# A change to a kernel

A Trainium2 kernel in Tile for eight cores. Each change is traced through the code before it is run; then its result is given, and at the end why.

## The inputs

From the reference program:

~~~python
D_MODEL = 1024
BATCH = 1
SEQ = 1024
DEPTH = 2
N_MIXERS = 2
N_RET_LAYERS = (DEPTH + N_MIXERS - 1) // N_MIXERS
N_NA_LAYERS = DEPTH // N_MIXERS
MIX_WIDTH = D_MODEL
MEM_LEN = 256
MEM_HEADS = 4
MEM_WIDTH = D_MODEL // 4
MEM_HEAD_DIM = MEM_WIDTH // MEM_HEADS
TOK_WIDTH = MIX_WIDTH - MEM_WIDTH
RET_HEADS = 6
RET_HEAD_DIM = TOK_WIDTH // RET_HEADS
RET_CHUNK = 128
RET_ROPE_BASE = 10000.0
GN_EPS = 1e-5
NA_HEADS = 12
NA_HEAD_DIM = TOK_WIDTH // NA_HEADS
GRID_W = 64
NA_WIN_R = 8
NA_WIN_C = 16
NA_QB = 16
NA_KB = 32
FFN_HIDDEN = ((8 * D_MODEL + 3 * 256 - 1) // (3 * 256)) * 256
EPS = 1e-6
kernel_name = "hybrid_retention_natten_memory_encoder"
_drawn_inputs = setup_float32
def setup_float32(seed: int = 0) -> dict:
    key = jax.random.key(0)
    ks = jax.random.split(key, 16)
    f32 = jnp.float32
    x = jax.random.normal(ks[0], (BATCH, SEQ, D_MODEL), f32)
    mem = jax.random.normal(ks[1], (BATCH, MEM_LEN, D_MODEL), f32)
    norm_g = 1.0 + 0.02 * jax.random.normal(ks[2], (DEPTH, 4, D_MODEL), f32)
    mem_norm_g = 1.0 + 0.02 * jax.random.normal(ks[3], (D_MODEL,), f32)
    mem_w_kv = jax.random.normal(ks[4], (D_MODEL, 2 * MEM_WIDTH), f32) * D_MODEL ** -0.5
    ret_w_in = jax.random.normal(ks[5], (N_RET_LAYERS, D_MODEL, 4 * TOK_WIDTH + MEM_WIDTH), f32) * D_MODEL ** -0.5
    ret_w_out = jax.random.normal(ks[6], (N_RET_LAYERS, MIX_WIDTH, D_MODEL), f32) * MIX_WIDTH ** -0.5
    ret_gn_g = 1.0 + 0.02 * jax.random.normal(ks[7], (N_RET_LAYERS, TOK_WIDTH), f32)
    ret_gn_b = 0.02 * jax.random.normal(ks[8], (N_RET_LAYERS, TOK_WIDTH), f32)
    base = jnp.log(-jnp.log(1.0 - 2.0 ** (-5.0 - jnp.arange(RET_HEADS, dtype=f32))))
    ret_decay = base[None, None, :] + 0.05 * jax.random.normal(ks[9], (N_RET_LAYERS, 2, RET_HEADS), f32)
    na_w_in = jax.random.normal(ks[10], (N_NA_LAYERS, D_MODEL, 3 * TOK_WIDTH + MEM_WIDTH), f32) * D_MODEL ** -0.5
    na_w_out = jax.random.normal(ks[11], (N_NA_LAYERS, MIX_WIDTH, D_MODEL), f32) * MIX_WIDTH ** -0.5
    na_rpb = 0.1 * jax.random.normal(ks[12], (N_NA_LAYERS, NA_HEADS, 2 * NA_WIN_R - 1, 2 * NA_WIN_C - 1), f32)
    ffn_w_in = jax.random.normal(ks[13], (DEPTH, D_MODEL, 2 * FFN_HIDDEN), f32) * D_MODEL ** -0.5
    ffn_w_out = jax.random.normal(ks[14], (DEPTH, FFN_HIDDEN, D_MODEL), f32) * FFN_HIDDEN ** -0.5
    return {"x": x, "mem": mem, "norm_g": norm_g, "mem_norm_g": mem_norm_g, "mem_w_kv": mem_w_kv,
            "ret_w_in": ret_w_in, "ret_w_out": ret_w_out, "ret_gn_g": ret_gn_g, "ret_gn_b": ret_gn_b,
            "ret_decay": ret_decay, "na_w_in": na_w_in, "na_w_out": na_w_out, "na_rpb": na_rpb,
            "ffn_w_in": ffn_w_in, "ffn_w_out": ffn_w_out}
def setup_float32(seed=0):
    import zlib
    import numpy as np
    out = dict(_drawn_inputs(seed))
    spreads = {}
    factors = {'mem_norm_g': 8.0, 'ret_gn_g': 12.435, 'ret_gn_b': 26.221, 'na_rpb': 25.409}
    for name, (base, spread) in spreads.items():
        noise = np.random.default_rng([zlib.crc32(name.encode()), seed]).standard_normal(out[name].shape)
        drawn = base * np.exp(spread * noise) if base else spread * noise
        out[name] = __import__('jax').numpy.asarray(drawn.astype(out[name].dtype))
    for name, factor in factors.items():
        out[name] = (out[name] * factor).astype(out[name].dtype)
    return out
def setup_inputs():
    return {k: jnp.asarray(v).astype(jnp.bfloat16) for k, v in setup_float32(0).items()}
~~~

## The kernel

This version passes the check below. Parts that the changes do not touch are left out, as marked.

~~~python
import numpy as np
import ml_dtypes
import concourse.bass as bass
from concourse import mybir
from concourse.libnrt import get_dma_mask_from_physical, logical_to_physical_core_id, PhysicalAddress
from concourse.kernels.custom_comms.operand import DstId, remote_transfer
from contextlib import ExitStack
ACT = mybir.ActivationFunctionType
ALU = mybir.AluOpType
AX = mybir.AxisListType
BF = mybir.dt.bfloat16
F32 = mybir.dt.float32
NEG = -1e30
GROUPS = [list(range(8))]
NCH = 11
SCALE = 128 ** -0.5
def input_shard_spec():
# ... lines 18 to 30 stand in the diff
    p = np.arange(128)
    pb = np.zeros((8, 128, 1536))
    pf = np.zeros((8, 128, 304))
    BIG = 3e38
    for r in range(8):
        P, s = r // 2, r % 2
        loc = [128 * s + p, 128 * (1 - s) + p]
        for t in range(2):
# ... lines 39 to 51 left out
        T = 256 * P + qpos
        for k in range(3):
            j = k if k < P else k + 1
            for h in range(3):
                row = k * 3 + h
                if j < P:
                    pf[r, row, 12:268] = T - (256 * j + 255)
                    pf[r, row, 268 + h] = 1
# ... lines 60 to 71 stand in the diff
                    rs = min(max(qr - 4, 0), 8)
                    col = 274 + t * 10 + e
                    if rs <= kr < rs + 8:
                        pf[r, 32 * par + kr - qr + 7, col] = 1.0
                    else:
                        pf[r, 32 * par + 15, col] = NEG
                    pf[r, 32 * par + 16, col] = NEG
    ident = np.eye(128)
    rbase = np.zeros((128, 6, 2, 128))
# ... lines 81 to 85 left out
    shared = np.concatenate([ident, rbase.reshape(128, 1536)], axis=1)
    band = np.zeros((64, 64, 2, 64))
# ... lines 88 to 99 left out
def kernel(tc, ins, outs):
# ... lines 101 to 107 left out
    V, S, G, P = nc.vector, nc.scalar, nc.gpsimd, nc.tensor
    pid = nc.partition_id()
    sd = pid % 2
    with ExitStack() as es:
        const = es.enter_context(tc.tile_pool(name="const", bufs=1))
        wpool = es.enter_context(tc.tile_pool(name="wpool", bufs=1))
        ffw = es.enter_context(tc.tile_pool(name="ffw", bufs=3))
        act = es.enter_context(tc.tile_pool(name="act", bufs=1))
        work = es.enter_context(tc.tile_pool(name="work", bufs=2))
        small = es.enter_context(tc.tile_pool(name="small", bufs=3))
        psa = es.enter_context(tc.tile_pool(name="psa", bufs=4, space=bass.MemoryType.PSUM))
        psx = {}
        def open_ps(name, bufs):
            if psx:
                psx["cm"].__exit__(None, None, None)
            psx["cm"] = tc.tile_pool(name=name, bufs=bufs, space=bass.MemoryType.PSUM)
            psx["pool"] = psx["cm"].__enter__()
        open_ps("psb", 4)
        def bank(name="bk"):
            return psa.tile([128, 512], F32, name=name, tag="a")
        def bank2(name="bk2"):
            return psx["pool"].tile([128, 512], F32, name=name, tag="b")
        def trp(name="tr", pool=None):
            return (pool or psx["pool"]).tile([128, 1024], BF, name=name, tag="a" if pool else "b")
        def gate(dma, after):
# ... lines 133 to 152 stand in the diff
            allowed = [get_dma_mask_from_physical(phys(r), phys(q)) for q in peers]
            far = [i for i, m in enumerate(allowed) if m != 0xFFFF]
            near = [i for i, m in enumerate(allowed) if m == 0xFFFF]
            res = [0] * len(peers)
            pool = 0xFFFF
            for grp, lim in ((far, allowed[far[0]] if far else 0), (near, 0xFFFF)):
                if grp:
                    bits = [k for k in range(16) if (pool & lim) >> k & 1]
                    n = len(bits) // len(grp)
                    for x, i in enumerate(grp):
                        res[i] = sum(1 << k for k in bits[x * n:(x + 1) * n])
                        pool &= ~res[i]
            return res
        def send(plan, sem, acquire):
            for arm in tc.SwitchCoreId([mybir.EngineType.Pool], n=128):
                lg = arm.logical
                r = lg % 8
                def phys(q):
                    return logical_to_physical_core_id(lg - r + q, arm.pa.node_id, trn_type="TRN2")
                def masked(x):
                    todo = plan(x)
                    return list(zip(todo, masks(x, [t[0] for t in todo], phys)))
                trs = []
                for (q, src, dst), m in masked(r):
                    pa = PhysicalAddress.from_phys(phys(q))
                    trs.append(remote_transfer(dst_ids=[DstId(rid=pa.rid, pnc=pa.pnc)], dma_engine_mask=m,
                                               remote_sem=sem.sem, src=src, dst=dst))
                cc.remote_dma_fused(trs)
                inc = sum(bin(m).count("1") for x in range(8) for (d, _, _), m in masked(x) if d == r)
                cc.wait_inc(sem, inc, acquire=acquire)
        def swap(src, dst, sem):
            send(lambda r: [(r ^ 1, src, dst)], sem, [dst])
        dma = nc.sync.dma_start
        xb = work.tile([128, 1024], BF, name="xb", tag="xc")
# ... lines 187 to 189 left out
        ident = sh[:]
# ... lines 191 to 205 left out
        wk, _ = load_w(w0, "k", 768)
# ... lines 207 to 213 left out
        wv, _ = load_w(w0, "v", 1536)
        late1, late2 = [], []
        late1.append(dma(out=pb[:, 512:1536], in_=pb_d[bass.ds(pid * 128, 128), 512:1536]))
# ... lines 217 to 220 left out
        memt = work.tile([128, 2, 1024], BF, name="memt", tag="f4k")
        late1.append(dma(out=memt[:], in_=ins["mem"][0].rearrange("(t p) d -> p t d", p=128)))
        gr_mem = work.tile([128, 1024], BF, name="gr", tag="gr", bufs=1)
        late1.append(dma(out=gr_mem[:], in_=ins["mem_norm_g"][:].partition_broadcast(128)))
        gng = const.tile([128, 384], BF, name="gng")
        gnb = const.tile([128, 384], BF, name="gnb")
        late1.append(dma(out=gng[:], in_=ins["ret_gn_g"][0, colsl(0, 384)].partition_broadcast(128)))
        late1.append(dma(out=gnb[:], in_=ins["ret_gn_b"][0, colsl(0, 384)].partition_broadcast(128)))
# ... lines 229 to 231 left out
        wm, d = load_w(w0, "m", 3072, 128)
        late2.append(d)
        rpd = work.tile([64, 6, 2, 128], BF, name="rpd", tag="f4k")
        late2.append(dma(out=rpd[:].rearrange("p h v x -> p (h v x)"), in_=sh_d[0:64, 128:1664]))
        for par in range(2):
            for v in range(2):
                o = 64 * v + 32 * par
                late2.append(dma(out=rpd[32 * par:32 * par + 15, :, v, o:o + 31], in_=ins["na_rpb"][0, colsl(0, 6)].rearrange("h r x -> r h x")))
        band = ffw.tile([128, 32, 128], BF, name="band", tag="wi")
        late2.append(dma(out=band[:].rearrange("a k q -> a (k q)"), in_=band_d[:, :]))
        def load_wout(w):
            t = wpool.tile([128, 4, 1024], BF, name="wo", tag="wo")
            ds = [dma(out=t[:, 0:3, :], in_=w[colsl(0, 384), :].rearrange("(k p) n -> p k n", p=128)),
                  dma(out=t[:, 3, :], in_=w[colsl(768, 128), :])]
            return t, ds
        wo, ds = load_wout(ins["ret_w_out"][0])
        late2 += ds
        pgs = [load_pg(0)]
        def load_win(l, g0, g1):
            win = ins["ffn_w_in"][l].rearrange("(k p) n -> p k n", p=128)
            gs, ds = [], []
            for gi in range(2 * g0, min(2 * g1, NCH), 2):
                n = min(2, NCH - gi) * 128
                t = ffw.tile([128, 8, 2, 256], BF, name="wi", tag="wi")
                for gu in range(2):
                    ds.append(dma(out=t[:, :, gu, 0:n], in_=win[:, :, bass.ds(sd * 1408 + gu * 2816 + gi * 128, n)]))
                gs.append(t)
            return gs, ds
        def load_wf(l):
            wf = wpool.tile([128, NCH, 1024], BF, name="wf", tag="wf")
            src = ins["ffn_w_out"][l][bass.ds(sd * 1408, 1408), :].rearrange("(c p) n -> p c n", p=128)
            return wf, lambda a, b: dma(out=wf[:, a:b, :], in_=src[:, a:b, :])
        neghalf = const.tile([128, 1], F32, name="neghalf")
        V.memset(neghalf[:], -0.5)
        warm = const.tile([128, 1], F32, name="warm")
        S.activation(warm[:], neghalf[:], ACT.Exp)
        def rstd(ss2, eps, v=None):
            v = v or small.tile([128, 1], F32, name="v", tag="rs_v")
            r = small.tile([128, 1], F32, name="r", tag="rs_r")
# ... lines 271 to 286 stand in the diff
            tok = xn[:, 0:512], xn[:, 512:1024]
            S.activation(tok[0], src[:, 0:512], ACT.Copy, scale=r[:])
            V.tensor_scalar(tok[1], src[:, 512:1024], r[:], None, op0=ALU.mult)
            for c in range(2):
                t = trp("nt%d" % c, psa)
                t2 = trp("nt2", psa) if c else t
                for k in range(4):
                    o = (k % 2 if c else k) * 128
                    P.transpose((t2 if k > 1 else t)[:, o:o + 128], tok[c][:, k * 128:(k + 1) * 128], ident)
                if c == 0:
                    done = V.tensor_tensor(dst[:, 0:4, :], t[:, 0:512].rearrange("p (k t) -> p k t", k=4),
                                           gT[:, gi * 16:gi * 16 + 4].unsqueeze(2).to_broadcast([128, 4, 128]), op=ALU.mult)
                else:
                    for k in range(2):
                        done = S.activation(dst[:, 4 + k, :], t[:, k * 128:(k + 1) * 128], ACT.Copy, scale=gT[:, gi * 16 + 4 + k:gi * 16 + 5 + k])
                    V.tensor_tensor(dst[:, 6:8, :], t2[:, 0:256].rearrange("p (k t) -> p k t", k=2),
                                    gT[:, gi * 16 + 6:gi * 16 + 8].unsqueeze(2).to_broadcast([128, 2, 128]), op=ALU.mult)
            return done
        h = act.tile([128, 1024], F32, name="h")
        aT = aTs[0]
        keep_warm(9)
        ss2 = sumsq(xb[:])
        gT = const.tile([128, 64], F32, name="gT")
        t = trp("gTp", psa)
        P.transpose(t[:, 0:64], grow[:], ident[0:64, 0:64])
        V.tensor_copy(gT[:], t[:, 0:64])
        msq = const.tile([128, 1], F32, name="msq")
        done = to_T(xb[:], rstd(ss2, 1e-6, msq), 0, aT[:, 0])
        keep_warm(5, done)
        swap(aT[:, 0], aT[:, 1], cc.sems[0])
        G.tensor_copy(h[:], xb[:])
        lg = const.tile([128, 6], F32, name="lg")
        gate(S.activation(lg[:], dec[:].rearrange("p d h -> p (d h)"), ACT.Exp), done)
        V.tensor_scalar(lg[:], lg[:], -1.0, None, op0=ALU.mult)
# ... lines 321 to 324 left out
        def proj_tok(aT, w, evac, tiles=(0, 1)):
# ... lines 326 to 336 left out
        raws = []
        def rope_evac(o):
            def evac(t, ps):
# ... lines 340 to 345 left out
                for (x, y) in ((0, 64), (64, 0)):
                    sn = pb[:, 256 + t * 128 + x:256 + t * 128 + x + 64].unsqueeze(1).to_broadcast([128, 3, 64])
                    V.tensor_tensor(b[:, :, x:x + 64], raw[:, :, y:y + 64], sn, op=ALU.mult)
                V.tensor_tensor(o[:, t], a[:], b[:], op=ALU.add)
            return evac
        def heads_T(src, name):
            o = act.tile([128, 3, 256], BF, name=name)
            for u in range(2):
                t = trp()
                for hh in range(3):
                    P.transpose(t[:, hh * 128:(hh + 1) * 128], src[:, u, hh, :], ident)
                S.copy(o[:, :, u * 128:(u + 1) * 128], t[:, 0:384].rearrange("p (h t) -> p h t", h=3))
# ... lines 358 to 361 left out
        def v_evac(t, ps):
            S.copy(vb[:, t].rearrange("p h d -> p (h d)"), ps)
            for d in range(2):
                (G if d else V).tensor_tensor(vfb[:, t, 3 * d:3 * d + 3, :], vb[:, t], kdec[:, t, 3 * d:3 * d + 3].unsqueeze(2).to_broadcast([128, 3, 128]), op=ALU.mult)
        proj_tok(aT, wk, rope_evac(kr))
        for d in late1:
            gate(d, raws[0])
        proj_tok(aT, wv, v_evac)
        lgs = small.tile([128, 6], F32, name="lgs")
        lsel = small.tile([128, 1], F32, name="lsel")
        V.tensor_tensor(lgs[:], lg[:], pf[:, 268:274], op=ALU.mult)
        V.tensor_reduce(lsel[:], lgs[:], axis=AX.X, op=ALU.add)
        c9 = const.tile([9, 256], BF, name="c9")
        S.activation(c9[:], pf[0:9, 12:268], ACT.Exp, scale=lsel[0:9, :])
        qj = act.tile([128, 3, 3, 256], BF, name="qj", tag="A")
        for j in range(3):
            for h0, n in ((0, 2), (2, 1)):
                b = bank2("cjp")
# ... lines 380 to 386 stand in the diff
            for hh in range(h0, h0 + n):
                for t in range(2):
                    P.matmul(b[:, (hh - h0) * 256:(hh - h0 + 1) * 256], lhsT=kr[:, t, hh, :], rhs=vfb[:, t, hh::3, :], start=(t == 0), stop=(t == 1))
            st_done = (V.tensor_copy if h0 else S.copy)(st[:, :, h0:h0 + n, :].rearrange("p d h e -> p h d e"), b[:, 0:n * 256].rearrange("p (h d e) -> p h d e", h=n, d=2))
        def state_plan(r):
            res = []
            for q in range(r % 2, 8, 2):
                if q != r:
                    slot = r // 2 if r < q else r // 2 - 1
                    res.append((q, st[:, 0 if q > r else 1].rearrange("p h e -> p (h e)"), rx[:, slot, :]))
            return res
        send(state_plan, cc.sems[1], [rx[:]])
        dmask = const.tile([128, 2, 3, 256], BF, name="dmask")
        for hh in range(3):
            t1 = work.tile([128, 2, 256], BF, name="t1", tag="f2k", bufs=3)
            t2 = work.tile([128, 2, 256], BF, name="t2", tag="f2k", bufs=3)
# ... lines 403 to 414 stand in the diff
        def g_evac(t, ps):
            gt = work.tile([128, 384], F32, name="gt", tag="f2k", bufs=3)
            S.activation(gt[:], ps, ACT.Tanh, scale=0.5)
            gs = work.tile([128, 384], BF, name="gs", tag="xb", bufs=3)
            V.scalar_tensor_tensor(gs[:], gt[:], 1.0, ps, op0=ALU.add, op1=ALU.mult)
            V.tensor_tensor(g1[:, t], gs[:], gng[:], op=ALU.mult)
            G.tensor_tensor(g2[:, t], gs[:], gnb[:], op=ALU.mult)
        for x in (gng, gnb):
            S.activation(x[:], x[:], ACT.Copy, scale=0.5)
        proj_tok(aT, wg, g_evac)
        qT = heads_T(qr, "qT")
        sT = act.tile([128, 2, 3, 256], BF, name="sT", tag="C")
        def scores(items, osl):
            b = bank2("sps")
            for i, (u, hh) in enumerate(items):
                P.matmul(b[:, i * 256:(i + 1) * 256], lhsT=kT[:, hh, u * 128:(u + 1) * 128], rhs=qT[:, hh, :], start=True, stop=True)
            V.scalar_tensor_tensor(osl(sT), b[:].rearrange("p (i t) -> p i t", i=2), SCALE, osl(dmask), op0=ALU.mult, op1=ALU.mult)
# ... lines 432 to 434 left out
        mT = work.tile([128, 2, 8, 128], BF, name="mT", tag="f4k")
        mk = act.tile([128, 256], BF, name="mk")
        mv = act.tile([128, 2, 128], BF, name="mv")
        def mem_T(t, r):
            xn = work.tile([128, 1024], BF, name="xn", tag="xn", bufs=2)
            for c in range(2):
                sl = slice(c * 512, (c + 1) * 512)
                xf = work.tile([128, 512], F32, name="xf", tag="f2k", bufs=3)
                S.activation(xf[:], memt[:, t, sl], ACT.Copy, scale=r[:])
                G.tensor_tensor(xn[:, sl], xf[:], gr_mem[:, sl], op=ALU.mult)
                b = trp("nt%d" % c)
                for k in range(4):
                    P.transpose(b[:, k * 128:(k + 1) * 128], xn[:, c * 512 + k * 128:c * 512 + (k + 1) * 128], ident)
# ... lines 448 to 458 left out
        def mem_attention(aT, wm, dst):
            mq = act.tile([128, 2, 256], BF, name="mq", tag="mq")
            V.memset(mq[:], 0.0)
            def evac(c, ps):
                for o in range(2):
                    S.activation(mq[64 * o:64 * o + 64, o, :], ps[64 * o:64 * o + 64, :], ACT.Copy, scale=0.125)
            proj_T(aT, wm, 1, evac)
            yield
            ps, ris = [], []
            for t in (1, 0):
                sc = bank("msc")
                for hh in range(2):
                    P.matmul(sc[:, hh * 256:(hh + 1) * 256], lhsT=mq[:, hh, t * 128:(t + 1) * 128], rhs=mk[:], start=True, stop=True)
                mx = small.tile([128, 2], F32, name="mx", tag="mx")
                V.tensor_reduce(mx[:], sc[:].rearrange("p (h m) -> p h m", h=2), axis=AX.X, op=ALU.max, negate=True)
                p = work.tile([128, 2, 256], BF, name="mp", tag="xa", bufs=3)
                sm = small.tile([128, 2], F32, name="sm", tag="sm")
                for i in range(2):
                    S.activation(p[:, i, :], sc[:, i * 256:(i + 1) * 256], ACT.Exp, bias=mx[:, i:i + 1], accum_out=sm[:, i:i + 1])
                ri = small.tile([128, 2], F32, name="ri", tag="ri")
                V.reciprocal(ri[:], sm[:])
                ps.append(p)
                ris.append(ri)
            yield
            for t in (1, 0):
                p, ri = ps[1 - t], ris[1 - t]
                t_ = trp(pool=psa)
                for i in range(2):
                    for c in range(2):
                        o = (i * 2 + c) * 128
                        P.transpose(t_[:, o:o + 128], p[:, i, c * 128:(c + 1) * 128], ident)
                pT = work.tile([128, 512], BF, name="mpT", tag="xb", bufs=3)
                V.tensor_copy(pT[:], t_[:, 0:512])
# ... lines 492 to 501 stand in the diff
        bflat = bias[:].rearrange("p h e k -> p (h e) k")
        def bias_rows():
            gate(V.tensor_copy(oneh[:], pf[0:64, 274:294]), raws[2])
            b = bank("rselp")
            for hh in range(6):
                for v in range(2):
                    P.matmul(b[:, v * 120 + hh * 20:v * 120 + (hh + 1) * 20], lhsT=rpd[:, hh, v, :], rhs=oneh[:], start=True, stop=True)
            S.copy(rsel[:].rearrange("p v h e -> p (v h e)"), b[:, 0:240])
        def bias_cols(g0, g1, after=None):
            for kg in range(4 * g0, 4 * g1, 4):
                b = bank2("bps")
                for u in range(4):
                    kc = kg + u
                    m = P.matmul(b[:, u * 120:(u + 1) * 120], lhsT=band[:, kc % 32, :], rhs=rsel[:, kc // 32].rearrange("p h e -> p (h e)"), start=True, stop=True)
                    if after is not None:
                        gate(m, after)
                (V.tensor_copy if kg // 4 % 2 else S.copy)(bflat[:, :, kg:kg + 4], b[:, 0:480].rearrange("p (k n) -> p n k", k=4))
        yn = act.tile([128, 2, 512], BF, name="yn", tag="O")
        def ret_out(t):
            yp = bank2("yp")
            for hh in range(3):
                o = hh * 128
                for u in range(2):
                    P.matmul(yp[:, o:o + 128], lhsT=sT[:, u, hh, t * 128:(t + 1) * 128], rhs=vb[:, u, hh, :], start=(u == 0), stop=False)
                for j in range(3):
                    P.matmul(yp[:, o:o + 128], lhsT=qj[:, j, hh, t * 128:(t + 1) * 128], rhs=rx[:, j, hh * 128:(hh + 1) * 128], start=False, stop=(j == 2))
# ... lines 528 to 535 left out
            V.tensor_scalar(ve[:], mv3[:, :, 1], 1e-5, None, op0=ALU.add)
            G.tensor_tensor(rs3[:], ve[:], neghalf[:].to_broadcast([128, 3]), op=ALU.pow)
            return yp, mv3, rs3
        def ret_gate(t, yp, mv3, rs3):
            nb3 = small.tile([128, 3], F32, name="nb3", tag="nb3")
            V.scalar_tensor_tensor(nb3[:], mv3[:, :, 0], -1.0, rs3[:], op0=ALU.mult, op1=ALU.mult)
            for i in range(3):
                S.activation(yn[:, t, i * 128:(i + 1) * 128], yp[:, i * 128:(i + 1) * 128], ACT.Identity, bias=nb3[:, i:i + 1], scale=rs3[:, i:i + 1])
            V.tensor_tensor(yn[:, t, 0:384], yn[:, t, 0:384], g1[:, t], op=ALU.mult)
            V.tensor_tensor(yn[:, t, 0:384], yn[:, t, 0:384], g2[:, t], op=ALU.add)
        mem_T(0, mem_r[0])
        for j in range(3):
            V.tensor_tensor(qj[:, j], qj[:, j], qT[:], op=ALU.mult)
        y1 = ret_out(1)
        mem_T(1, mem_r[1])
        y0 = ret_out(0)
        mem_kv()
        ma = mem_attention(aT, wm, yn[:, :, 384:512])
# ... lines 554 to 556 left out
        next(ma)
        bias_cols(0, 4)
        ret_gate(0, *y0)
        bias_cols(4, 8)
        next(ma)
        def give(pss, i):
            sb = work.tile([128, 1024], BF, name="sb", tag="sb", bufs=1)
            S.copy(sb[:, 0:512], pss[0][:])
# ... lines 565 to 572 stand in the diff
            bz = small.tile([128, 2], F32, name="bz", tag="bz")
            zg = work.tile([128, 1024], F32, name="zg", tag="f4k")
            sls = [slice(0, 512), slice(512, 1024)]
            def ztimesh(c):
                junk = work.tile([128, 512], BF, name="junk", tag="junk", bufs=1)
                S.activation(junk[:], zg[:, sls[c]], ACT.Square, scale=1.0 / 32, accum_out=cz[:, c:c + 1])
                junk2 = work.tile([128, 512], BF, name="junk2", tag="junk2", bufs=1)
                V.tensor_tensor_reduce(junk2[:], zg[:, sls[c]], h[:, sls[c]], 2.0 / 1024, 0.0 if c == 0 else bz[:, 0:1], op0=ALU.mult, op1=ALU.add, accum_out=bz[:, c:c + 1])
            for c in range(2):
# ... lines 582 to 588 stand in the diff
                    ztimesh(0)
            if bf_out is not None:
                for c in range(2):
                    V.scalar_tensor_tensor(bf_out[:, sls[c]], zg[:, sls[c]], r[:], h[:, sls[c]], op0=ALU.mult, op1=ALU.add)
                return
            keep_warm(5, z)
            if not early0:
                ztimesh(0)
            ztimesh(1)
            u = small.tile([128, 1], F32, name="u1", tag="u1")
            V.tensor_scalar(u[:], cz[:, 0:1], cz[:, 1:2], r[:], op0=ALU.add, op1=ALU.mult)
            V.tensor_scalar(u[:], u[:], bz[:, 1:2], r[:], op0=ALU.add, op1=ALU.mult)
            uop = V.tensor_scalar(msq[:], u[:], msq[:], None, op0=ALU.add)
            keep_warm(3, uop)
            r2 = small.tile([128, 1], F32, name="r2", tag="rs_r")
            G.tensor_tensor(r2[:], msq[:], neghalf[:], op=ALU.pow)
            for c in range(2):
                hw = V.scalar_tensor_tensor(h[:, sls[c]], zg[:, sls[c]], r[:], h[:, sls[c]], op0=ALU.mult, op1=ALU.add)
                tc.add_manual_dep(hw.ins, uop.ins.name, mybir.DependencyInfo(mybir.DependencyClass.NoSync, mybir.DependencyReason.DATA), reason="order")
                if c == 0:
                    keep_warm(1, hw)
            return to_T(h[:], r2, gi, dst)
        def mix_out(o, wo, i, fill=None):
            mix = work.tile([128, 2, 4, 128], BF, name="mix", tag="mix", bufs=1)
            for t in (1, 0):
                t_ = trp(pool=psa)
                for c in range(4):
                    P.transpose(t_[:, c * 128:(c + 1) * 128], o[:, t, c * 128:(c + 1) * 128], ident)
                (S.copy if t else V.tensor_copy)(mix[:, t].rearrange("p c t -> p (c t)"), t_[:, 0:512])
            for t in (1, 0):
                ps = [bank("wo%d" % c) for c in range(2)]
                for c in range(2):
                    for k in range(4):
                        P.matmul(ps[c][:], lhsT=mix[:, t, k, :], rhs=wo[:, k, c * 512:(c + 1) * 512], start=(k == 0), stop=(t == 1 and k == 3))
# ... lines 623 to 630 stand in the diff
        marks = []
        def ffn(l, gs, wf, **kw):
            aT = aTs[2 * l + 1]
            hT = act.tile([128, NCH, 256], BF, name="hT", tag="A")
            for gi in range(0, NCH, 2):
                n = min(2, NCH - gi)
                w = gs[gi // 2]
                bs = []
                for gu in range(2):
                    b = bank("gu%d" % gu)
                    bs.append(b)
                    if gi == 0:
                        for t in range(2):
                            for c in range(n):
                                o = c * 256 + t * 128
                                for k in range(8):
                                    P.matmul(b[:, o:o + 128], lhsT=w[:, k, gu, c * 128:(c + 1) * 128], rhs=aT[:, t, k, :], start=(k == 0), stop=(k == 7))
                    else:
                        for c in range(n):
                            for k in range(8):
                                P.matmul(b[:, c * 256:(c + 1) * 256], lhsT=w[:, k, gu, c * 128:(c + 1) * 128], rhs=aT[:, :, k, :], start=(k == 0), stop=(k == 7))
                m = n * 256
                th = work.tile([128, 512], F32, name="th", tag="f2k", bufs=3)
                marks.append(S.activation(th[:, 0:m], bs[0][:, 0:m], ACT.Tanh, scale=0.5))
                u = work.tile([128, 512], F32, name="u", tag="f2k", bufs=3)
                V.scalar_tensor_tensor(u[:, 0:m], th[:, 0:m], 1.0, bs[0][:, 0:m], op0=ALU.add, op1=ALU.mult)
                V.tensor_tensor(hT[:, gi:gi + n, :].rearrange("p c t -> p (c t)"), u[:, 0:m], bs[1][:, 0:m], op=ALU.mult)
            for t in (1, 0):
                ps = [bank("fo%d" % c) for c in range(2)]
                for c in range(2):
                    for k in range(NCH):
                        P.matmul(ps[c][:], lhsT=hT[:, k, t * 128:(t + 1) * 128], rhs=wf[:, k, c * 512:(c + 1) * 512], start=(k == 0), stop=(t == 1 and k == NCH - 1))
                        if c == 1 and k == 2 and t == 0:
# ... lines 664 to 680 stand in the diff
        wv, _ = load_w(w1, "v", 1536)
        wq, _ = load_w(w1, "q", 0)
        wm, _ = load_w(w1, "m", 2304, 128)
        wo, _ = load_wout(ins["na_w_out"][0])
        pgs.append(load_pg(2))
        ffn(0, gs, wf, gi=2, dst=aTs[2][:, 0])
        aT = aTs[2]
        swap(aT[:, 0], aT[:, 1], cc.sems[7])
# ... lines 689 to 705 stand in the diff
            for o in range(2):
# ... lines 707 to 725 stand in the diff
                    gs1, ds = load_win(1, 0, 3)
                    gate(ds[0], mxi)
                    wf1, part = load_wf(1)
                    part(0, 4)
                    gs1 += load_win(1, 3, 4)[0]
                    part(4, 8)
                    gs1 += load_win(1, 4, 5)[0]
                    part(8, 11)
                    gs1 += load_win(1, 5, 6)[0]
                    pgs.append(load_pg(3))
                p = work.tile([128, 640], BF, name="np", tag="xa", bufs=3)
                sm = small.tile([128, 1], F32, name="nsm", tag="nsm")
                S.activation(p[:], sp[:, 0:640], ACT.Exp, bias=mx[:], accum_out=sm[:])
                ri = small.tile([128, 1], F32, name="nri", tag="nri")
                V.reciprocal(ri[:], sm[:])
                t_ = trp(pool=psa)
                for e in range(5):
                    P.transpose(t_[:, e * 128:(e + 1) * 128], p[:, e * 128:(e + 1) * 128], ident)
                pT = work.tile([128, 640], BF, name="npT", tag="xb", bufs=3)
# ... lines 745 to 753 stand in the diff
        ffn(1, gs1, wf1, bf_out=hb)
# ... lines 755 to 761 stand in the diff
            for arm in tc.SwitchCoreId([mybir.EngineType.Pool], n=128):
                lg = arm.logical
                r = lg % 8
                def phys(q):
                    return logical_to_physical_core_id(lg - r + q, arm.pa.node_id, trn_type="TRN2")
                if r:
                    pa = PhysicalAddress.from_phys(phys(0))
                    c2.remote_dma_fused([remote_transfer(
                        dst_ids=[DstId(rid=pa.rid, pnc=pa.pnc)],
                        dma_engine_mask=get_dma_mask_from_physical(phys(r), phys(0)),
                        remote_sem=c2.sems[r - 1].sem, src=hb[:], dst=fslot(r))])
                else:
                    c2.wait_entry_barrier(synchronizes=[f[:] for f in fins])
                    for q in range(1, 8):
                        m = get_dma_mask_from_physical(phys(q), phys(0))
                        c2.wait_inc(c2.sems[q - 1], bin(m).count("1"), acquire=[fslot(q)])
# ... lines 778 to 782 left out
~~~

## The check

Each version is built for the chip and then run in the instruction-level simulator with its race detector on. The run must end, and the outputs must be finite and agree with the reference within bounds. A version can fail by a data race, a semaphore race, a deadlock, NaN or inf, wrong values, a read of memory that it has not written, or a refusal by the build. The simulator fills memory that was never written with NaN and refuses most reads of bytes that still belong to an earlier tile. Tile gives a tile its slot at its first write; tiles of one tag take their slots in the order in which the code first writes them, while other ready work may be reordered; a deadlock over slots is found when the kernel is built.

## Change 1, to the kernel above

~~~diff
--- before.py
+++ after.py
@@ -18,13 +18,10 @@
     return {"x": (None, ("core_a", "core_b", "hbm"), None)}
 def _kv_slots(q):
     P, s = q // 2, q % 2
-    if P == 0:
-        return {(1, 0): 2, (1, 1): 3}
-    if P == 3:
-        return {(2, 0): 2, (2, 1): 3}
-    if s == 0:
-        return {(P - 1, 0): 5, (P - 1, 1): 2, (P + 1, 0): 3, (P + 1, 1): 4}
-    return {(P - 1, 0): 2, (P - 1, 1): 4, (P + 1, 0): 5, (P + 1, 1): 3}
+    if P in (0, 3):
+        return {1 if P == 0 else 2: slice(1, 5, 3)}
+    lo, hi = (P - 1, P + 1) if s == 0 else (P + 1, P - 1)
+    return {lo: slice(0, 2, 1), hi: slice(4, 6, 1)}
 def _tables():
     half = 64
     inv = 10000.0 ** (-np.arange(half) / half)
@@ -60,12 +57,13 @@
                 else:
                     pf[r, row, 12:268] = 256 * j - T
                     pf[r, row, 268 + 3 + h] = 1
-        chunk = {0: 2 * P + s, 1: 2 * P + 1 - s}
-        for (pp, j), slot in _kv_slots(r).items():
-            chunk[slot] = 2 * pp + (s if j == 0 else 1 - s)
+        chunk = {2: 2 * P + s, 3: 2 * P + 1 - s}
+        for pp, sl in _kv_slots(r).items():
+            for j, slot in enumerate(range(6)[sl]):
+                chunk[slot] = 2 * pp + (s if j == 0 else 1 - s)
         for t in range(2):
             for e in range(10):
-                slot = e // 2 if e < 8 else (5 if t == 0 else 4)
+                slot = t + e // 2
                 kr = 2 * chunk[slot] + e % 2 if slot in chunk else -1
                 for par in range(2):
                     qr = 4 * P + 2 * (s if t == 0 else 1 - s) + par
@@ -133,20 +131,22 @@
             tc.add_manual_dep(dma.ins, after.ins.name, mybir.DependencyInfo(mybir.DependencyClass.Sync, mybir.DependencyReason.DATA), reason="order of the loads")
         zeros = const.tile([128, 512], BF, name="zeros")
         V.memset(zeros[:], 0.0)
-        def keep_warm(n, after=None):
+        def keep_warm(n, after=None, sync=True):
             b = bank2("warm") if "sp" not in psx else psx["pool"].tile([128, 1024], F32, name="warm", tag="sp")
             for _ in range(n):
                 m = P.matmul(b[:, 0:512], lhsT=zeros[:, 0:128], rhs=zeros[:], start=True, stop=True)
                 if after is not None:
-                    tc.add_manual_dep(m.ins, after.ins.name, mybir.DependencyInfo(mybir.DependencyClass.Sync, mybir.DependencyReason.DATA), reason="pace")
+                    tc.add_manual_dep(m.ins, after.ins.name, mybir.DependencyInfo(mybir.DependencyClass.Sync if sync else mybir.DependencyClass.NoSync, mybir.DependencyReason.DATA), reason="pace")
         def colsl(base, n):
             return bass.ds(sd * n + base, n)
         aTs = [act.tile([128, 2, 8, 128], BF, name="aT%d" % i) for i in range(2)] * 2
         rcv = [act.tile([128, 1024], BF, name="rcv%d" % i) for i in range(2)] * 2
         rx = act.tile([128, 3, 384], BF, name="rx")
         kv = act.tile([128, 6, 768], BF, name="kv")
-        G.memset(kv[:, 2:6, :], 0.0)
-        shared_outs = [t[:] for t in aTs[:2] + rcv[:2] + [rx, kv]]
+        for sl in (slice(0, 2), slice(4, 6)):
+            G.memset(kv[:, sl, :], 0.0)
+        even = act.tile([128, 2, 8], BF, name="even")
+        shared_outs = [t[:] for t in aTs[:2] + rcv[:2] + [rx, kv, even]]
         cm = tc.collective(replica_groups=GROUPS, shared_outs=shared_outs, sems=12)
         cc = cm.__enter__()
         def masks(r, peers, phys):
@@ -271,16 +271,15 @@
             V.tensor_scalar(v[:], ss2[:, 0:1], ss2[:, 1:2], eps, op0=ALU.add, op1=ALU.add)
             G.tensor_tensor(r[:], v[:], neghalf[:], op=ALU.pow)
             return r
-        def sumsq(src, on_act=False):
+        def sumsq(src, after=None):
             ss2 = small.tile([128, 2], F32, name="ss2", tag="ss2")
             junk = work.tile([128, 512], BF, name="junk", tag="junk", bufs=1)
-            S.activation(junk[:], src[:, 0:512], ACT.Square, scale=1.0 / 32, accum_out=ss2[:, 0:1])
-            if on_act:
-                junk = work.tile([128, 512], BF, name="junk", tag="junk", bufs=1)
-                S.activation(junk[:], src[:, 512:1024], ACT.Square, scale=1.0 / 32, accum_out=ss2[:, 1:2])
-            else:
-                junk2 = work.tile([128, 512], BF, name="junk2", tag="junk2", bufs=1)
-                V.tensor_tensor_reduce(junk2[:], src[:, 512:1024], src[:, 512:1024], 1.0 / 1024, 0.0, op0=ALU.mult, op1=ALU.add, accum_out=ss2[:, 1:2])
+            a = S.activation(junk[:], src[:, 0:512], ACT.Square, scale=1.0 / 32, accum_out=ss2[:, 0:1])
+            junk2 = work.tile([128, 512], BF, name="junk2", tag="junk2", bufs=1)
+            b = V.tensor_tensor_reduce(junk2[:], src[:, 512:1024], src[:, 512:1024], 1.0 / 1024, 0.0, op0=ALU.mult, op1=ALU.add, accum_out=ss2[:, 1:2])
+            if after is not None:
+                gate(a, after)
+                gate(b, after)
             return ss2
         def to_T(src, r, gi, dst):
             xn = work.tile([128, 1024], BF, name="xn", tag="xn", bufs=2)
@@ -380,7 +379,7 @@
                 for hh in range(n):
                     r = j * 3 + h0 + hh
                     P.matmul(b[:, hh * 256:(hh + 1) * 256], lhsT=ident[0:9, r:r + 1].to_broadcast([9, 128]), rhs=c9[:], start=True, stop=True)
-                S.copy(qj[:, j, h0:h0 + n, :].rearrange("p h t -> p (h t)"), b[:, 0:n * 256])
+                V.tensor_copy(qj[:, j, h0:h0 + n, :].rearrange("p h t -> p (h t)"), b[:, 0:n * 256])
         st = act.tile([128, 2, 3, 128], BF, name="st")
         for h0, n in ((0, 2), (2, 1)):
             b = bank2("kvp")
@@ -403,12 +402,12 @@
             gate(S.activation(t1[:].rearrange("p a b -> p (a b)"), pb[:, 512:1024], ACT.Exp, scale=lg[:, hh:hh + 1]), raws[1])
             S.activation(t2[:].rearrange("p a b -> p (a b)"), pb[:, 1024:1536], ACT.Exp, scale=lg[:, 3 + hh:4 + hh])
             V.tensor_tensor(dmask[:, :, hh, :], t1[:], t2[:], op=ALU.add)
-        mem_ss = [sumsq(memt[:, t, :], True) for t in range(2)]
-        mem_r = [rstd(x, 1e-6) for x in mem_ss]
         qr = work.tile([128, 2, 3, 128], BF, name="qr", tag="xc")
         proj_tok(aT, wq, rope_evac(qr))
         for d in late2:
             gate(d, raws[2])
+        mem_ss = [sumsq(memt[:, t, :], raws[3]) for t in range(2)]
+        mem_r = [rstd(x, 1e-6) for x in mem_ss]
         kT = heads_T(kr, "kT")
         g1 = act.tile([128, 2, 384], BF, name="g1")
         g2 = act.tile([128, 2, 384], BF, name="g2")
@@ -492,10 +491,10 @@
                 ob = bank("mo")
                 for i in range(2):
                     for c in range(2):
-                        P.matmul(ob[:, i * 64:(i + 1) * 64], lhsT=pT[:, (i * 2 + c) * 128:(i * 2 + c + 1) * 128], rhs=mv[:, c, i * 64:i * 64 + 64], start=(c == 0), stop=(c == 1))
+                        last = P.matmul(ob[:, i * 64:(i + 1) * 64], lhsT=pT[:, (i * 2 + c) * 128:(i * 2 + c + 1) * 128], rhs=mv[:, c, i * 64:i * 64 + 64], start=(c == 0), stop=(c == 1))
                 V.tensor_tensor(dst[:, t].rearrange("p (h d) -> p h d", h=2), ob[:, 0:128].rearrange("p (h d) -> p h d", h=2),
                                 ri[:].unsqueeze(2).to_broadcast([128, 2, 64]), op=ALU.mult)
-            yield
+            yield last
         rsel = const.tile([128, 2, 6, 20], BF, name="rsel")
         oneh = const.tile([64, 20], BF, name="oneh")
         bias = act.tile([128, 6, 20, 64], BF, name="bias")
@@ -565,8 +564,8 @@
             V.tensor_copy(sb[:, 512:1024], pss[1][:])
             swap(sb[:], rcv[i][:], cc.sems[2 + i])
         def add_partner(ps, i, c):
-            P.matmul(ps[c][:], lhsT=ident, rhs=rcv[i][:, c * 512:(c + 1) * 512], start=False, stop=True)
-        def take(ps, i, eps, gi=None, dst=None, bf_out=None, early0=False):
+            return P.matmul(ps[c][:], lhsT=ident, rhs=rcv[i][:, c * 512:(c + 1) * 512], start=False, stop=True)
+        def take(ps, last, i, eps, gi=None, dst=None, bf_out=None, early0=False):
             pg = pgs[i]
             ss2 = small.tile([128, 2], F32, name="ss2", tag="ss2")
             cz = small.tile([128, 2], F32, name="cz", tag="cz")
@@ -582,7 +581,7 @@
                 junk = work.tile([128, 512], BF, name="junk", tag="junk", bufs=1)
                 S.activation(junk[:], ps[c][:], ACT.Square, scale=1.0 / 32, accum_out=ss2[:, c:c + 1])
                 if c == 1:
-                    keep_warm(8)
+                    keep_warm(8, last, False)
                     r = rstd(ss2, eps)
                 z = V.tensor_tensor(zg[:, sls[c]], ps[c][:], pg[:, sls[c]], op=ALU.mult)
                 if c == 0 and early0 and bf_out is None:
@@ -623,8 +622,8 @@
                 if t:
                     give(ps, i)
             for c in range(2):
-                add_partner(ps, i, c)
-            done = take(ps, i, 1e-6, i + 1, aTs[i + 1][:, 0])
+                last = add_partner(ps, i, c)
+            done = take(ps, last, i, 1e-6, i + 1, aTs[i + 1][:, 0])
             swap(aTs[i + 1][:, 0], aTs[i + 1][:, 1], cc.sems[6 + i])
             if fill:
                 fill(done)
@@ -664,17 +663,14 @@
                             add_partner(ps, 2 * l + 1, 0)
                 if t:
                     give(ps, 2 * l + 1)
-            add_partner(ps, 2 * l + 1, 1)
-            take(ps, 2 * l + 1, 4e-6, early0=True, **kw)
-        gs, ds = load_win(0, 0, 3)
+            last = add_partner(ps, 2 * l + 1, 1)
+            take(ps, last, 2 * l + 1, 4e-6, early0=True, **kw)
+        gs, ds = load_win(0, 0, 2)
         gate(ds[0], raws[2])
         wf, part = load_wf(0)
-        part(0, 4)
-        gs += load_win(0, 3, 4)[0]
-        part(4, 8)
-        gs += load_win(0, 4, 5)[0]
-        part(8, 11)
-        gs += load_win(0, 5, 6)[0]
+        part(0, 6)
+        part(6, 11)
+        gs += load_win(0, 2, 6)[0]
         pgs.append(load_pg(1))
         mix_out(yn, wo, 0, lambda after: bias_cols(8, 16, after))
         wk, _ = load_w(w1, "k", 768)
@@ -689,17 +685,23 @@
         open_ps("psc", 2)
         psx["sp"] = True
         def k_evac(c, ps):
-            (V.tensor_copy if c == 1 else S.copy)(kv[:, 0:2, c * 128:(c + 1) * 128], ps.rearrange("p (t x) -> p t x", t=2))
-        dones = []
+            (V.tensor_copy if c == 1 else S.copy)(kv[:, 2:4, c * 128:(c + 1) * 128], ps.rearrange("p (t x) -> p t x", t=2))
         def v1_evac(t, ps):
-            dones.append((V.tensor_copy if t else S.copy)(kv[:, t, 384:768], ps))
+            (V.tensor_copy if t else S.copy)(kv[:, 2 + t, 384:768], ps)
+        def send_kv(i, sem):
+            col = slice(i * 384, (i + 1) * 384)
+            def plan(r):
+                res = [(q, kv[:, 2:4, col], kv[:, _kv_slots(q)[r // 2], col])
+                       for q in range(r % 2, 8, 2) if r // 2 in _kv_slots(q)]
+                if len(res) == 1:
+                    res.append((r ^ 1, zeros[:, 0:8], even[:, i, :]))
+                return res
+            send(plan, sem, [kv[:, 0:2, col], kv[:, 4:6, col], even[:, i, :]])
         proj_tok(aT, wv, v1_evac, (0,))
         proj_T(aT, wk, 3, k_evac)
+        send_kv(0, cc.sems[9])
         proj_tok(aT, wv, v1_evac, (1,))
-        def kv_plan(r):
-            return [(q, kv[:, j, :], kv[:, slot, :]) for q in range(r % 2, 8, 2)
-                    for (pp, j), slot in _kv_slots(q).items() if pp == r // 2]
-        send(kv_plan, cc.sems[9], [kv[:, 2:6, :]])
+        send_kv(1, cc.sems[10])
         qz = act.tile([128, 6, 256], BF, name="qz", tag="C")
         gate(G.memset(qz[:], 0.0), marks[3])
         def q_evac(c, ps):
@@ -707,19 +709,19 @@
                 S.activation(qz[64 * o:64 * o + 64, 2 * c + o, :], ps[64 * o:64 * o + 64, :], ACT.Copy, scale=0.125)
         proj_T(aT, wq, 3, q_evac)
         O = act.tile([128, 2, 512], BF, name="O", tag="O")
-        for _ in mem_attention(aT, wm, O[:, :, 384:512]):
+        for mem_last in mem_attention(aT, wm, O[:, :, 384:512]):
             pass
         for t in (1, 0):
             for hh in range(6):
                 pr = hh // 2
-                last = 5 if t == 0 else 4
                 sp = psx["pool"].tile([128, 1024], F32, name="sp", tag="sp")
                 bs = bias[:, hh, t * 10:(t + 1) * 10, :].rearrange("p e k -> p (e k)")
                 q_ = qz[:, hh, t * 128:(t + 1) * 128]
-                P.matmul(sp[:, 0:512], lhsT=ident, rhs=bs[:, 0:512], start=True, stop=False)
-                P.matmul(sp[:, 0:512], lhsT=q_, rhs=kv[:, 0:4, pr * 128:(pr + 1) * 128], start=False, stop=True)
+                m = P.matmul(sp[:, 0:512], lhsT=ident, rhs=bs[:, 0:512], start=True, stop=False)
+                tc.add_manual_dep(m.ins, mem_last.ins.name, mybir.DependencyInfo(mybir.DependencyClass.NoSync, mybir.DependencyReason.DATA), reason="order")
+                P.matmul(sp[:, 0:512], lhsT=q_, rhs=kv[:, t:t + 4, pr * 128:(pr + 1) * 128], start=False, stop=True)
                 P.matmul(sp[:, 512:640], lhsT=ident, rhs=bs[:, 512:640], start=True, stop=False)
-                P.matmul(sp[:, 512:640], lhsT=q_, rhs=kv[:, last, pr * 128:(pr + 1) * 128], start=False, stop=True)
+                P.matmul(sp[:, 512:640], lhsT=q_, rhs=kv[:, t + 4, pr * 128:(pr + 1) * 128], start=False, stop=True)
                 mx = small.tile([128, 1], F32, name="nmx", tag="nmx")
                 mxi = V.tensor_reduce(mx[:], sp[:, 0:640], axis=AX.X, op=ALU.max, negate=True)
                 if t == 1 and hh == 0:
@@ -745,9 +747,8 @@
                 V.tensor_copy(pT[:], t_[:, 0:640])
                 ov = bank("ov")
                 for e in range(5):
-                    slot = e if e < 4 else last
                     v0 = 384 + hh * 64
-                    P.matmul(ov[:, 0:64], lhsT=pT[:, e * 128:(e + 1) * 128], rhs=kv[:, slot, v0:v0 + 64], start=(e == 0), stop=(e == 4))
+                    P.matmul(ov[:, 0:64], lhsT=pT[:, e * 128:(e + 1) * 128], rhs=kv[:, t + e, v0:v0 + 64], start=(e == 0), stop=(e == 4))
                 S.activation(O[:, t, hh * 64:(hh + 1) * 64], ov[:, 0:64], ACT.Copy, scale=ri[:])
         mix_out(O, wo, 2)
         hb = work.tile([128, 1024], BF, name="hb", tag="xc")
@@ -755,7 +756,7 @@
         cm.__exit__(None, None, None)
         fins = [wpool.tile([128, 3, 1024], BF, name="fin%d" % i, tag="w" + nm) for i, nm in enumerate("kvq")]
         for f in fins:
-            V.memset(f[:], 0.0)
+            gate(V.memset(f[:], 0.0), marks[8])
         def fslot(r):
             return fins[r // 3][:, r % 3, :]
         with tc.collective(replica_groups=GROUPS, shared_outs=[f[:] for f in fins], sems=7) as c2:
~~~

### Trace

1. Inventory in diff order.
- `_kv_slots`: own chunks move to slots 2, 3. Neighbours are slices, (0,2), (4,6), or 1 and 4 at the ends.
- `_tables`: `slot = t + e // 2`.
- `keep_warm`: optional NoSync edge.
- `kv` memset on slots 0:2 and 4:6; new tile `even` [128,2,8] BF, shared.
- `sumsq`: second half always on Vector, optional gate.
- `qj` evacuation goes from Scalar to Vector.
- `mem_ss` and `mem_r` move behind the q projection and are gated on `raws[3]`.
- `mem_attention` yields `last`; `add_partner` returns its matmul; `take` gains `last`.
- `load_win(0, ...)` is regrouped; `wf` loads in two parts.
- k/v evacuation goes to slots 2:4; `send_kv` runs twice, on sems 9 and 10.
- Scores and outputs read slots t..t+4, with a NoSync edge to `mem_last`.
- The `fins` memset is gated on `marks[8]`.

2. Do slots and masks name the same chunks?
- P=0, s=0: slots 2, 3 hold chunks 0, 1; `range(6)[slice(1,5,3)]` is 1, 4, holding chunks 2, 3. Rows 0 to 3 have rs=0, needing chunks 0 to 3. t=0 reads slots 0..4 and t=1 reads 1..5; both include 1 to 4.
- P=1, s=0: slots 0..5 hold chunks 0..5. Chunk 2 needs 0..4 (qr 5 reaches row 8) and t=0 reads those. Chunk 3 needs 1..5 and t=1 reads those.
- P=1, s=1: `lo, hi` is (2, 0). Slots 0, 1 hold 5, 4; slots 2, 3 hold 3, 2; slots 4, 5 hold 1, 0. t=0 (chunk 3) sees 5,4,3,2,1; t=1 (chunk 2) sees 4,3,2,1,0. Both are complete.
- P=3, s=0: slots 2, 3 are 6, 7 and slots 1, 4 are 4, 5, which are rows 8 to 15.
The sender's order (its slots 2, 3 = j 0, 1) matches `enumerate(range(6)[sl])`.

3. Slots never received: for P=0 and 3 these are slots 0 and 5. They are zeroed by `G.memset(kv[:, sl, :], 0.0)`, and their mask has kr=-1, giving NEG. No NaN and no unwritten read arises there.

4. `send_kv` plan by hand.
- r=0: q=2 qualifies (keys {0,2}); q=4 has {1,3} and q=6 has {2}. One entry, so `(1, zeros[:, 0:8], even[:, i, :])` is appended.
- r=2: q=0 and q=4. r=4: q=2 and q=6. r=6: q=4, plus the filler to 7.
- Shapes: source `kv[:, 2:4, col]` is [128,2,384]; destination 0:2, 4:6 or 1:5:3 is also [128,2,384]. The filler is [128,8] on both sides.
`zeros` is memset once and never rewritten. `even` is never read, and is acquired as `even[:, i, :]`.

5. Can the semaphores be met wrongly? Printed uses: 0, 1, 2+i (2 to 5), 6 and 8 from `6 + i` for i=0, 2, 7, 9 and now 10, with `sems=12`. Each has one wait, for the sum of mask bits over every sender naming r. Core 0 counts its bits from 2 and from 1; core 2 counts from 0 and 4. Because `masked(x)` uses the same plan for sending and counting, the totals agree.

6. Could the engine masks come out empty or illegal? With one far and one near peer, far takes `pool & lim` and near the rest, non-empty since lim is not 0xFFFF. Two near peers get 8 each. Two far peers share the first one's limit; whether 0→1 is far depends on a routine not printed, so nothing rests on it.

7. Does the split exchange race? `send_kv(0)` reads columns 0:384 of slots 2, 3 while `v1_evac` for t=1 writes `kv[:, 3, 384:768]`: disjoint bytes. Arrivals land in slots 0, 1, 4, 5, never in 2, 3; the stepped 1:5:3 touches only 1 and 4. The Trainium skill requires the full completion count before landed data is read; `wait_inc` with acquire over slots 0:2 and 4:6 supplies it before `kv[:, t:t+4, ...]`.

8. Does the Pool wait inside the first send block the second for ever? Every core's first send needs only its own keys, which need `aT[:, 1]`, already waited on by sems[7]. All cores send before waiting, so no cross-core cycle forms.

9. `sumsq(memt[:, t, :], raws[3])`: is there an index 3? `raws[1]` is used after the k projection alone, and `rope_evac` runs again for two q tiles, with `raws[2]` used just after. The append lies in left-out lines, but one per evac gives four. Numerics: Square with 1/32 and the reduce with 1/1024 both yield sums over 1024. The `ss2`, `rs_v` and `rs_r` tags have 3 buffers; the printed code allocates no other `rs_r` tile between the two results and their use in `mem_T`.

10. Vector `qj` copy: PSUM F32 to SBUF BF, legal for Vector. It merely lengthens Vector's queue.

11. `wi` ring of 3: band, gi0, gi2 fill it. `load_win(0, 2, 6)` gives gi 4, 6, 8, 10, six tiles in all. gi4 waits for band, released by `bias_cols(8, 16)` in the fill of `mix_out`, which uses `pgs[0]`, loaded earlier. gi6 waits for the ffn's gi0 step, and so on. Does `wf` now sit behind a blocked load? It precedes them, since `part(0, 6)` and `part(6, 11)` come first and cover 11 chunks. `load_pg(1)` follows gi10, whose slot frees after gi4 is consumed, before `take` needs it. No cycle.

12. New edges. `keep_warm(8, last, False)`: both ends are on TensorE and `last` is earlier in the code. In `ffn`, `last` is bound to the c=1 add; both `take` calls pass the arguments in the new order. `mem_last` ends as the third yield, a matmul; earlier None yields are overwritten. All score matmuls follow it in code, and nothing that `mem_last` needs waits for a slot or a result of theirs, so the edge forms no cycle here. The retention caller ignores yielded values.

13. `marks[8]`: six marks per ffn (gi 0..10), so index 8 is the third of `ffn(1)`, traced before `fins`. The memsets still precede the second collective's barrier.

14. Space: `even` adds 32 bytes per partition and no other tile grows.

15. Weighing: no fault follows from the printed lines. The riskiest new access is the remote write into stepped slots 1 and 4 beside local writes to 2 and 3; it is closed by the disjoint slices and by `send(plan, sem, [kv[:, 0:2, col], kv[:, 4:6, col], even[:, i, :]])`. Residual doubt lies in fusing transfers of unequal shape and in the unseen mask routine. The forecast is a pass.

Verdict before the run: it passes the check (chance of passing: 83 in 100).

### Result

The version was refused by the build.

~~~text
AssertionError: expected contiguous dims after the partition dim: ap=[[4608, 128], [768, 2], [1, 384]]
~~~

## Trying a fix

The assertion wants one contiguous run after the partition dim. In the printed pattern 4608 is the row of `kv` (6 times 768), `[768, 2]` steps over two slots and `[1, 384]` is one column half. That is `kv[:, 2:4, col]`, the source in `send_kv`: each 384-element run is followed by a gap of 384, so the two slots do not merge. Splitting the columns while sending slot pairs set this off; step 4 compared only shapes. The destinations `0:2` and `4:6` have the same gap, and `1:5:3` also skips whole slots, so a column-major `kv` alone would not cure the end cores. The repair tried here supplies one slot's half per transfer, paired j to slot. The acquired pairs have the same pattern and are listed by slot as well.

~~~diff
--- before.py
+++ after.py
@@ -692,10 +692,11 @@
             col = slice(i * 384, (i + 1) * 384)
             def plan(r):
-                res = [(q, kv[:, 2:4, col], kv[:, _kv_slots(q)[r // 2], col])
-                       for q in range(r % 2, 8, 2) if r // 2 in _kv_slots(q)]
+                res = [(q, kv[:, 2 + j, col], kv[:, slot, col])
+                       for q in range(r % 2, 8, 2) if r // 2 in _kv_slots(q)
+                       for j, slot in enumerate(range(6)[_kv_slots(q)[r // 2]])]
                 if len(res) == 1:
                     res.append((r ^ 1, zeros[:, 0:8], even[:, i, :]))
                 return res
-            send(plan, sem, [kv[:, 0:2, col], kv[:, 4:6, col], even[:, i, :]])
+            send(plan, sem, [kv[:, slot, col] for slot in (0, 1, 4, 5)] + [even[:, i, :]])
         proj_tok(aT, wv, v1_evac, (0,))
         proj_T(aT, wk, 3, k_evac)
~~~

Every source and destination becomes `[[4608, 128], [1, 384]]`, so the assertion holds. End cores send two transfers and middle cores four, the counts of the passing kernel; `masked` gives sender and receiver the same totals. The filler guard for a single transfer no longer fires, so `even` is only declared and acquired, a small new risk. The build stopped early, so a slot deadlock or race elsewhere may still be hidden. A pass is likely. Chance of passing: 77 in 100.

The patched version passed the check.

The run confirms that one slot's half per transfer is accepted; the patched version was not run on a chip. The patch cures the fault for the check. The cause names the source, but the message fits `kv[:, 0:2, col]` and `kv[:, 4:6, col]` equally, as destinations or as entries of the `acquire=` list. The patch changed all of these at once, so the run does not tell which one the assertion met first, nor whether it also tests the `acquire=` list. Given up are the slot-pair transfers and the filler: `if len(res) == 1` never holds. A `kv` with each half stored together would keep the step-1 pairs.

## Why change 1 failed

The deciding rule is that each SBUF operand of a remote transfer, as this kernel builds it, is one contiguous run per partition. It is read from the message, which asks for "contiguous dims after the partition dim" but does not name the operand, and from the run of the patch. Before the change the plan sent `kv[:, j, :]`, a single run of 768 elements, into `kv[:, slot, :]`, so neither a half row nor a slot pair ever reached `remote_transfer`.

On a chip. The build refuses this version, so no program exists and nothing reaches a chip.

The trace in hindsight. Step 4 is where the fault was missed, though what it states of the shapes is true. It closed the operands on equal shape and formed no strides. Step 7 named the "stepped 1:5:3" and asked only about races, and step 15 repeated that. It placed the doubt in "fusing transfers of unequal shape" and the unseen mask routine, not in each operand's layout.

The printed code gave a hint, though not the rule: the other printed remote operands are one run per partition, such as `aT[:, 0]`, `sb[:]`, `rx[:, slot, :]`, `hb[:]` and the source in `state_plan`, which ends in `.rearrange("p h e -> p (h e)")`.

Step 8 also erred in its premise. It took the wait in `send` as something inside Pool; `cc.wait_inc` by default only declares a count and holds no engine. Its conclusion that no cross-core cycle forms is unaffected, and the patched version passed with both sends in place.

To carry over. When a change alters how an SBUF buffer passed to `remote_transfer` is sliced, in columns or in slots, write out source and destination as [step, count] pairs and check that the dims after the partition form one contiguous run; equal shapes do not show it.
